# A change to a kernel

A Trainium2 kernel in Tile for eight cores. Each change is traced through the code before it is run; then its result is given, and at the end why.

## The inputs

From the reference program:

~~~python
D_MODEL = 1024
BATCH = 1
SEQ = 512
DEPTH = 1
D_MIX = D_MODEL
D_POOL = D_MIX // 2
D_CONV = D_MIX - D_POOL
POOL_WINDOWS = (2, 4, 8, 16)
N_POOL_GROUPS = len(POOL_WINDOWS)
POOL_GROUP_DIM = D_POOL // N_POOL_GROUPS
N_CONV_HEADS = 8
CONV_WIDTH = 3
D_IN_PROJ = D_POOL + 3 * D_CONV
N_EXPERTS = 32
TOP_K = 4
D_FF = D_MODEL
SWIGLU_LIMIT = 7.0
SWIGLU_ALPHA = 1.702
EXPERT_BLOCK = 128
PLE_DIM = 256
DEEPNORM_ALPHA = (2.0 * DEPTH) ** 0.25
DEEPNORM_BETA = (8.0 * DEPTH) ** -0.25
LN_EPS = 1e-5
kernel_name = "hybrid_pool_shortconv_moe_deepnorm"
_first_inputs = setup_float32
_narrow_inputs = setup_float32
~~~

The reference program's inputs, by name, type and shape, before any split over the cores:

~~~text
x: bfloat16 [1, 512, 1024]
p: bfloat16 [1, 1, 512, 256]
w_in: bfloat16 [1, 1024, 2048]
pool_mix: bfloat16 [1, 4, 128, 128]
pool_scale: bfloat16 [1, 512]
conv_w: bfloat16 [1, 3, 512]
w_out: bfloat16 [1, 1024, 1024]
ln1_g: bfloat16 [1, 1024]
ln1_b: bfloat16 [1, 1024]
router_w: bfloat16 [1, 1024, 32]
router_b: bfloat16 [1, 32]
w_gate_up: bfloat16 [1, 32, 1024, 2048]
b_gate_up: bfloat16 [1, 32, 2048]
w_down: bfloat16 [1, 32, 1024, 1024]
b_down: bfloat16 [1, 32, 1024]
ln2_g: bfloat16 [1, 1024]
ln2_b: bfloat16 [1, 1024]
ple_proj: bfloat16 [1, 256, 1024]
ple_gate_w: bfloat16 [1, 1024, 1024]
ple_gate_b: bfloat16 [1, 1024]
ln3_g: bfloat16 [1, 1024]
ln3_b: bfloat16 [1, 1024]
~~~

## The kernel

This version passes the check below.

~~~python
import numpy as np
import ml_dtypes
import concourse.bass as bass
import concourse.tile as tile
from concourse import mybir
BF = mybir.dt.bfloat16
F32 = mybir.dt.float32
ALU = mybir.AluOpType
ACTF = mybir.ActivationFunctionType
PSUM = bass.MemoryType.PSUM
SYNC = mybir.DependencyInfo(mybir.DependencyClass.Sync, mybir.DependencyReason.DATA)
AX = ("core_a", "core_b", "hbm")
ALPHA = 2.0 ** 0.25
S = 96
NE = 4
EPS = 1e-5
DEPTH = 5
def input_shard_spec():
    return {
        "w_gate_up": (None, AX, None, None),
        "b_gate_up": (None, AX, None),
        "w_down": (None, AX, None, None),
        "b_down": (None, AX, None),
    }
def _tables():
    bf = ml_dtypes.bfloat16
    ident = np.eye(128)
    t = np.arange(128)
    upper = (t[:, None] < t[None, :]).astype(np.float64)
    ones = np.ones((128, 128))
    sel = np.zeros((128, 4, 64))
    for p in range(128):
        for n in range(4):
            sel[p, n, n * 16 + p % 16] = 1.0
    avg = np.zeros((128, 128))
    for p in range(128):
        avg[p, p % 64] = 1.0 / 1024
        avg[p, p % 64 + 64] = 1.0 / 1024
    iota = np.broadcast_to(np.arange(S), (128, S))
    base = np.concatenate([ident, upper, ones, sel.reshape(128, 256), avg, iota], axis=1)
    pms = np.zeros((8, 128, 384))
    for r in range(8):
        w = (2, 4, 8, 16)[r // 2]
        pm = np.zeros((128, 3, 128))
        for tt in range(128):
            cnt = min(tt + 1, w)
            for k in range(w):
                if tt - k >= 0:
                    pm[tt - k, 0, tt] += 1.0 / cnt
                    pm[tt - k, 1, tt] += 1.0 / w
                else:
                    pm[tt - k + 128, 2, tt] += 1.0 / w
            pm[tt, 0, tt] -= 1.0
            pm[tt, 1, tt] -= 1.0
        pms[r] = pm.reshape(128, 384)
    return base.astype(bf), pms.astype(bf)
def kernel(tc, ins, outs):
    nc = tc.nc
    out = outs[0]
    cb_np, pm_np = _tables()
    cb_d = nc.inline_tensor(cb_np, name="cst_bf")
    pm_d = nc.inline_tensor(pm_np, name="cst_pool")
    x = ins["x"][0]
    w_in = ins["w_in"][0]
    w_out = ins["w_out"][0]
    wgu = ins["w_gate_up"][0]
    wdn = ins["w_down"][0]
    G8 = [list(range(8))]
    from contextlib import ExitStack
    with ExitStack() as st:
        wp = st.enter_context(tc.tile_pool(name="wring", bufs=12))
        cp = st.enter_context(tc.tile_pool(name="const", bufs=1))
        pp = st.enter_context(tc.tile_pool(name="psum", bufs=2, space=PSUM))
        recv1 = cp.tile([128, 4, 1024], BF, name="recv1")
        x1 = cp.tile([128, 2, 4, 512], BF, name="x1")
        gall = cp.tile([128, 4, 32], F32, name="gall")
        recv2 = cp.tile([128, 4, 1024], BF, name="recv2")
        every = cp.tile([128, 4, 1024], BF, name="every")
        cc = st.enter_context(tc.collective(
            replica_groups=G8, shared_outs=[recv1[:], x1[:], gall[:], recv2[:], every[:]], sems=8))
        sem = cc.sems
        pid = nc.partition_id()
        g = pid // 2
        chain = []
        def wdma(o, i):
            d = nc.sync.dma_start(out=o, in_=i)
            if len(chain) >= DEPTH:
                tc.add_manual_dep(d.ins, chain[-DEPTH].ins.name, SYNC, reason="throttle")
            chain.append(d)
            for _ in range(2 if len(chain) % 2 else 0):
                if pend:
                    nc.sync.dma_start(out=pend[0][0], in_=pend[0][1])
                    pend.pop(0)
            return d
        def after(i, *pre):
            for p_ in pre:
                tc.add_manual_dep(i.ins, p_.ins.name, SYNC, reason="order")
            return i
        stA = ExitStack()
        ap_ = stA.enter_context(tc.tile_pool(name="phaseA", bufs=1))
        xb = ap_.tile([128, 4, 1024], BF, name="xb")
        x_v = x.rearrange("(n p) d -> p n d", p=128)
        NCB = 768 + S
        cb = cp.tile([128, NCB], BF, name="cb")
        w_in_v = w_in.rearrange("(k p) (s c) -> p k s c", p=128, s=4)
        wi = {}
        for s_ in range(4):
            wi[s_] = ap_.tile([128, 8, 64], BF, name=f"wi{s_}")
        def wi_load(eng, s_):
            eng.dma_start(out=wi[s_][:], in_=w_in_v[:, :, s_, bass.ds(pid * 64, 64)])
        nc.scalar.dma_start(out=cb[:], in_=cb_d[:, :])
        nc.sync.dma_start(out=xb[:, 0:2], in_=x_v[:, 0:2])
        nc.sync.dma_start(out=xb[:, 2:4], in_=x_v[:, 2:4])
        wi_load(nc.scalar, 0)
        wi_load(nc.sync, 2)
        pm = ap_.tile([128, 3, 128], BF, name="pm")
        nc.scalar.dma_start(out=pm[:], in_=pm_d[bass.ds(pid, 1), :, :].squeeze(0).rearrange("p (i t) -> p i t", i=3))
        wi_load(nc.sync, 3)
        wi_load(nc.sync, 1)
        ident = cb[:, 0:128]
        upper = cb[:, 128:256]
        ones = cb[:, 256:384]
        vec1 = ap_.tile([4, 128], BF, name="vec1")
        cwv = ins["conv_w"][0][:, bass.ds(pid * 64, 64)]
        nc.gpsimd.dma_start(out=vec1[0:3, 0:64], in_=cwv)
        nc.gpsimd.dma_start(out=vec1[0:3, 64:128], in_=cwv)
        nc.gpsimd.dma_start(out=vec1[3:4, :], in_=ins["pool_scale"][:, bass.ds(g * 128, 128)])
        pmix = ap_.tile([64, 128], BF, name="pmix")
        nc.gpsimd.dma_start(out=pmix[:], in_=ins["pool_mix"][0].rearrange("g c d -> (g c) d")[bass.ds(pid * 64, 64), :])
        wo_p = ap_.tile([128, 1024], BF, name="wo_p")
        nc.sync.dma_start(out=wo_p[:], in_=w_out[bass.ds(g * 128, 128), :])
        wo_c = ap_.tile([128, 1024], BF, name="wo_c")
        for hh in range(2):
            nc.sync.dma_start(out=wo_c[64 * hh:64 * hh + 64, :], in_=w_out[bass.ds(pid * 64 + 512, 64), :])
        pend = []
        rw = ap_.tile([128, 8, 32], BF, name="rw")
        pend.append((rw[:], ins["router_w"][0].rearrange("(k p) e -> p k e", p=128)))
        vec = ap_.tile([80, 128], BF, name="vec")
        pend.append((vec[64:72, :], ins["ln1_g"][0].rearrange("(k c) -> k c", c=128)))
        pend.append((vec[72:80, :], ins["ln1_b"][0].rearrange("(k c) -> k c", c=128)))
        pend.append((vec[0:64, :], ins["b_gate_up"][0].rearrange("e (f c) -> (e f) c", c=128)))
        rb = ap_.tile([1, 32], BF, name="rb")
        pend.append((rb[:], ins["router_b"][:, :]))
        xo = cp.tile([128, 512], BF, name="xo")
        xo_v = x.rearrange("(n r j) d -> r n j d", n=4, r=8)
        for hh in range(2):
            pend.append((xo[64 * hh:64 * hh + 64, :], xo_v[bass.ds(pid, 1), :, :, 512 * hh:512 * hh + 512].squeeze(0)))
        bc = {}
        def bc_load(nm, pool=cp):
            t = pool.tile([128, 512], BF, name="bc_" + nm, bufs=1)
            bc[nm] = t
            return t[:], ins[nm][0].rearrange("(h f) -> h f", h=2).unsqueeze(1).to_broadcast([2, 64, 512])
        pend.append(bc_load("ln1_g"))
        pend.append(bc_load("ln1_b"))
        avgf = cp.tile([128, 128], F32, name="avgf")
        identf = cp.tile([128, 128], F32, name="identf")
        onesf = cp.tile([128, 64], F32, name="onesf")
        iota = cp.tile([128, S], F32, name="iota")
        mhalf = cp.tile([128, 1], F32, name="mhalf")
        nc.gpsimd.memset(onesf[:], 1.0)
        nc.gpsimd.memset(mhalf[:], -0.5)
        nc.gpsimd.tensor_copy(identf[:], ident)
        nc.gpsimd.tensor_copy(avgf[:], cb[:, 640:768])
        nc.gpsimd.tensor_scalar(iota[:], cb[:, 768:768 + S], -2000.0, None, ALU.add)
        gu_t, dn_t = {}, {}
        def load_gu(e, c):
            src = wgu[e].rearrange("(k p) (u f) -> p k u f", p=128, u=2)
            t = wp.tile([128, 8, 2, 256], BF, name="wch", tag="wch")
            gu_t[e, c] = t
            for u in range(2):
                for q in range(2):
                    wdma(t[:, 4 * q:4 * q + 4, u, :], src[:, 4 * q:4 * q + 4, u, 256 * c:256 * c + 256])
        def load_dn(e, d):
            src = wdn[e].rearrange("(f p) d -> p f d", p=128)
            t = wp.tile([128, 8, 512], BF, name="wch", tag="wch")
            dn_t[e, d] = t
            for q in range(4):
                wdma(t[:, 2 * q:2 * q + 2, :], src[:, 2 * q:2 * q + 2, 512 * d:512 * d + 512])
        for e in range(2):
            for c in range(4):
                load_gu(e, c)
            for d in range(2):
                load_dn(e, d)
        dumz = ap_.tile([128, 512], BF, name="dumz")
        nc.vector.memset(dumz[:], 0.0)
        wps = pp.tile([128, 512], F32, name="y", tag="y")
        for _ in range(8):
            nc.tensor.matmul(wps[:], dumz[:, 0:128], dumz[:], start=True, stop=True)
        xT = ap_.tile([128, 8, 514], BF, name="xT")
        nc.vector.memset(xT[:, :, 0:2], 0.0)
        for n in range(4):
            for q in range(2):
                ps = pp.tile([128, 4, 128], BF, name="tp", tag=("tp", "cmb")[q])
                for k in range(4):
                    kk = 4 * q + k
                    nc.tensor.transpose(ps[:, k, :], xb[:, n, 128 * kk:128 * kk + 128], ident)
                dst = xT[:, 4 * q:4 * q + 4, 2 + 128 * n:130 + 128 * n]
                if q == 0:
                    nc.vector.tensor_copy(dst, ps[:])
                else:
                    nc.scalar.copy(dst, ps[:])
        v_ps = pp.tile([128, 4, 64], F32, name="gu", tag="gu")
        for n in range(4):
            for k in range(8):
                vlast = nc.tensor.matmul(v_ps[:, n, :], xT[:, k, 2 + 128 * n:130 + 128 * n], wi[0][:, k, :], start=(k == 0), stop=(k == 7))
        ps = pp.tile([128, 4], BF, name="tp", tag="tp")
        after(nc.tensor.transpose(ps[:], vec1[:], ident[0:4, 0:4]), vlast)
        vc1 = ap_.tile([128, 4], F32, name="vc1")
        nc.vector.tensor_copy(vc1[:], ps[:])
        diag = ap_.tile([128, 3, 128], BF, name="diag")
        for q in range(3):
            nc.vector.tensor_scalar(diag[:, q, :], ident, vc1[:, q:q + 1], None, ALU.mult)
        v_sb = ap_.tile([128, 4, 64], BF, name="v_sb")
        nc.scalar.copy(v_sb[:], v_ps[:])
        def chan(dst, w, lo, cnt):
            for k in range(8):
                for hh in range(2):
                    nc.tensor.matmul(dst[64 * hh:64 * hh + 64, 0:cnt], w[:, k, :], xT[:, k, lo + 256 * hh:lo + 256 * hh + cnt], start=(k == 0), stop=(k == 7))
        c_ps = pp.tile([128, 258], F32, name="y", tag="y")
        chan(c_ps, wi[2], 0, 258)
        c_sb = ap_.tile([128, 258], F32, name="c_sb")
        nc.scalar.copy(c_sb[:], c_ps[:])
        d_ps = pp.tile([64, 4, 128], F32, name="cmb", tag="cmb")
        for n in range(4):
            nc.tensor.matmul(d_ps[:, n, :], v_sb[:, n, :], pm[:, min(n, 1), :], start=True, stop=(n == 0))
            if n:
                nc.tensor.matmul(d_ps[:, n, :], v_sb[:, n - 1, :], pm[:, 2, :], start=False, stop=True)
        vv_ps = pp.tile([128, 258], F32, name="y", tag="y")
        chan(vv_ps, wi[3], 0, 258)
        dT = ap_.tile([64, 4, 128], BF, name="dT")
        nc.scalar.copy(dT[:], d_ps[:])
        u_sb = ap_.tile([128, 258], BF, name="u_sb")
        nc.vector.tensor_mul(u_sb[:], vv_ps[:], c_sb[:])
        b_ps = pp.tile([128, 256], F32, name="gu", tag="gu")
        chan(b_ps, wi[1], 2, 256)
        yp_ps = pp.tile([128, 512], F32, name="cmb", tag="cmb")
        nc.tensor.matmul(yp_ps[:], pmix[:], dT[:].rearrange("c n t -> c (n t)"), start=True, stop=True)
        yP = ap_.tile([128, 512], BF, name="yP")
        nc.scalar.activation(yP[:], yp_ps[:], ACTF.Copy, scale=vc1[:, 3:4])
        cv_ps = pp.tile([128, 256], F32, name="tp", tag="tp")
        for k in range(3):
            nc.tensor.matmul(cv_ps[:], diag[:, k, :], u_sb[:, k:256 + k], start=(k == 0), stop=(k == 2))
        b_sb = ap_.tile([128, 256], F32, name="b_sb")
        nc.vector.tensor_copy(b_sb[:], b_ps[:])
        yC = ap_.tile([128, 256], BF, name="yC")
        nc.vector.tensor_mul(yC[:], cv_ps[:], b_sb[:])
        snd1 = ap_.tile([128, 2, 4, 512], BF, name="snd1")
        for d in range(2):
            sl = slice(512 * d, 512 * d + 512)
            for pr in range(2):
                two = []
                for hh in range(2):
                    n = pr + 2 * hh
                    ps = pp.tile([128, 512], F32, name="gu", tag=("gu", "y")[hh])
                    two.append((n, hh, ps))
                    nc.tensor.matmul(ps[:], yP[:, 128 * n:128 * n + 128], wo_p[:, sl], start=True, stop=False)
                for n, hh, ps in two:
                    nc.tensor.matmul(ps[:], yC[64 * hh:64 * hh + 64, 128 * pr:128 * pr + 128], wo_c[64 * hh:64 * hh + 64, sl], start=False, stop=True)
                for n, hh, ps in two:
                    if hh == 0:
                        nc.vector.tensor_copy(snd1[:, d, n, :], ps[:])
                    else:
                        nc.scalar.copy(snd1[:, d, n, :], ps[:])
            cc.remote_dma_broadcast_einops(recv1[:, :, sl], snd1[:, d], remote_sem=sem[d], rearrange="R (S j) n f -> S (R j) n f")
            cc.wait_inc(sem[d], 16, acquire=[recv1[:, :, sl]])
        ps = pp.tile([128, 80], BF, name="tp", tag="tp")
        nc.tensor.transpose(ps[:], vec[:], ident[0:80, 0:80])
        vcol = cp.tile([128, 80], F32, name="vcol")
        nc.vector.tensor_copy(vcol[:], ps[:])
        rwg = ap_.tile([128, 8, 32], F32, name="rwg")
        nc.vector.tensor_tensor(rwg[:], rw[:], vcol[:, 64:72].unsqueeze(2).to_broadcast([128, 8, 32]), ALU.mult)
        rwb = ap_.tile([128, 8, 32], F32, name="rwb")
        nc.vector.tensor_tensor(rwb[:], rw[:], vcol[:, 72:80].unsqueeze(2).to_broadcast([128, 8, 32]), ALU.mult)
        rbf = ap_.tile([1, 32], F32, name="rbf")
        nc.vector.tensor_copy(rbf[:], rb[:])
        cps = pp.tile([64, 2, 32], F32, name="tp", tag="tp")
        for k in range(8):
            nc.tensor.matmul(cps[:, 0, :], onesf[:, 0:64], rwg[:, k, :], start=(k == 0), stop=(k == 7))
        for k in range(8):
            nc.tensor.matmul(cps[:, 1, :], onesf[:, 0:64], rwb[:, k, :], start=(k == 0), stop=False)
        nc.tensor.matmul(cps[:, 1, :], onesf[0:1, 0:64], rbf[:], start=False, stop=True)
        c10 = ap_.tile([64, 2, 32], F32, name="c10")
        nc.vector.tensor_copy(c10[:], cps[:])
        dum = ap_.tile([64, 1], F32, name="dum")
        nc.scalar.activation(dum[:], c10[:, 0, 0:1], ACTF.Exp)
        def gather_own(recv):
            zp = pp.tile([128, 512], F32, name="cmb", tag="cmb")
            for hh in range(2):
                for n in range(4):
                    nc.tensor.matmul(zp[64 * hh:64 * hh + 64, :], cb[:, 384 + 64 * n:448 + 64 * n], recv[:, n, 512 * hh:512 * hh + 512], start=(n == 0), stop=(n == 3))
            return zp
        def zbuf(pool, nm):
            z = pool.tile([128, 513], F32, name=nm, bufs=1)
            nc.gpsimd.memset(z[:, 512:513], float(np.sqrt(512 * EPS)))
            return z
        def ln(pool, z, s2, gb, bb, outs_):
            nc.vector.tensor_scalar(s2[:, 2:3], s2[:, 0:1], -1.0, None, ALU.mult)
            sq = pool.tile([128, 513], BF, name="sq", tag="sq", bufs=1)
            nc.scalar.activation(sq[:], z[:], ACTF.Square, accum_out=s2[:, 1:2])
            mp = pp.tile([128, 3], F32, name="tp", tag="tp")
            mp_i = nc.tensor.matmul(mp[:], avgf[:], s2[:], start=True, stop=True)
            var = pool.tile([128, 1], F32, name="var", tag="var")
            nc.vector.tensor_scalar(var[:], mp[:, 0:1], mp[:, 2:3], mp[:, 1:2], ALU.mult, ALU.add)
            rstd = pool.tile([128, 1], F32, name="rstd", tag="rstd")
            nc.gpsimd.tensor_tensor(rstd[:], var[:], mhalf[:], ALU.pow)
            zg = pool.tile([128, 512], F32, name="zg", tag="zg", bufs=1)
            nc.vector.scalar_tensor_tensor(zg[:], z[:, 0:512], mp[:, 0:1], gb[:], ALU.subtract, ALU.mult)
            for o, cols in outs_:
                nc.vector.scalar_tensor_tensor(o[:, cols], zg[:, cols], rstd[:], bb[:, cols], ALU.mult, ALU.add)
            return mp, rstd, zg, mp_i
        lo, hi, full = slice(0, 256), slice(256, 512), slice(0, 512)
        def warm(cnt):
            wps = pp.tile([128, 512], F32, name="gu", tag="gu")
            for _ in range(cnt):
                nc.tensor.matmul(wps[:], cb[:, 0:128], cb[:, 0:512], start=True, stop=True)
        z = zbuf(ap_, "z")
        warm(8)
        zp = gather_own(recv1)
        s2 = cp.tile([128, 3], F32, name="s2a")
        nc.vector.scalar_tensor_tensor(z[:, 0:512], xo[:], ALPHA, zp[:], ALU.mult, ALU.add, accum_out=s2[:, 0:1])
        zT = []
        for q in range(2):
            ztp = pp.tile([128, 2, 128], F32, name="y", tag="y")
            for j in range(2):
                jj = 2 * q + j
                nc.tensor.transpose(ztp[:, j, :], z[:, 128 * jj:128 * jj + 128], identf[:])
            zTq = ap_.tile([128, 2, 128], F32, name=f"zT{q}")
            zT.append(zTq)
            nc.vector.tensor_copy(zTq[:], ztp[:])
        x1b = ap_.tile([128, 512], BF, name="x1b")
        x1f = cp.tile([128, 512], F32, name="x1f")
        ms, rstd, zg, _ = ln(ap_, z, s2, bc["ln1_g"], bc["ln1_b"], [])
        lp = pp.tile([64, 32], F32, name="gu", tag="gu")
        order = [0, 1, 4, 5, 2, 3, 6, 7]
        for k in order:
            nc.tensor.matmul(lp[:], zT[k % 4 // 2][:, k % 2, 64 * (k // 4):64 * (k // 4) + 64], rwg[:, k, :], start=(k == 0), stop=(k == 7))
        t1 = ap_.tile([64, 32], F32, name="t1")
        nc.vector.scalar_tensor_tensor(t1[:], c10[:, 0, :], ms[0:64, 2:3], lp[:], ALU.mult, ALU.add)
        lg = ap_.tile([64, 32], F32, name="lg")
        nc.vector.scalar_tensor_tensor(lg[:], t1[:], rstd[0:64, :], c10[:, 1, :], ALU.mult, ALU.add)
        mx = ap_.tile([64, 8], F32, name="mx")
        nc.vector.max(mx[:], lg[:])
        nm = ap_.tile([64, 1], F32, name="nm")
        nm_i = nc.vector.tensor_scalar(nm[:], mx[:, 0:1], -1.0, None, ALU.mult)
        ex = ap_.tile([64, 32], F32, name="ex")
        nc.scalar.activation(ex[:], lg[:], ACTF.Exp, bias=nm[:])
        dum2 = ap_.tile([64, 1], F32, name="dum2")
        nc.scalar.activation(dum2[:], ex[:, 0:1], ACTF.Sigmoid)
        after(nc.vector.scalar_tensor_tensor(x1b[:], zg[:], rstd[:], bc["ln1_b"][:], ALU.mult, ALU.add), nm_i)
        ssum = ap_.tile([64, 1], F32, name="ssum")
        exm = ap_.tile([64, 32], F32, name="exm")
        nc.vector.scalar_tensor_tensor(exm[:], lg[:], mx[:, 3:4], ex[:], ALU.is_ge, ALU.mult, accum_out=ssum[:])
        rs = ap_.tile([64, 1], F32, name="rs")
        nc.vector.reciprocal(rs[:], ssum[:])
        gown = ap_.tile([64, 32], F32, name="gown")
        gown_i = nc.vector.tensor_scalar(gown[:], exm[:], rs[:], None, ALU.mult)
        cc.remote_dma_broadcast_einops(gall[:], gown[:], remote_sem=sem[3], repeat="R (n j) f -> S (R j) n f", sizes={"n": 4})
        cc.remote_dma_broadcast_einops(x1[:], x1b[:], remote_sem=sem[2], repeat="R (h n j) f -> S (R j) h n f", sizes={"n": 4, "h": 2})
        cc.wait_inc(sem[3], 16, acquire=[gall[:]])
        cc.wait_inc(sem[2], 16, acquire=[x1[:]])
        vpid = nc.vector.partition_id()
        gl = cp.tile([128, 4, NE], F32, name="gl")
        nc.vector.tensor_copy(gl[:], gall[:, :, bass.ds(vpid * NE, NE)])
        ml = cp.tile([128, 4, NE], BF, name="ml")
        nc.vector.tensor_scalar(ml[:], gl[:], 0.0, None, ALU.is_gt)
        po_ps = pp.tile([128, 4, NE], F32, name="y", tag="y")
        for n in range(4):
            for i in range(n):
                nc.tensor.matmul(po_ps[:, n, :], ones, ml[:, i, :], start=(i == 0), stop=False)
            nc.tensor.matmul(po_ps[:, n, :], upper, ml[:, n, :], start=(n == 0), stop=True)
        tot_ps = pp.tile([128, NE], F32, name="gu", tag="gu")
        for n in range(4):
            po_last = nc.tensor.matmul(tot_ps[:], ones, ml[:, n, :], start=(n == 0), stop=(n == 3))
        wps = pp.tile([128, 512], F32, name="cmb", tag="cmb")
        for _ in range(5):
            after(nc.tensor.matmul(wps[:], cb[:, 0:128], cb[:, 0:512], start=True, stop=True), po_last)
        pm_ = cp.tile([128, 4, NE], F32, name="pm_")
        nc.vector.scalar_tensor_tensor(pm_[:], ml[:], -2000.0, po_ps[:], ALU.mult, ALU.add)
        Sd = cp.tile([128, NE, 4, S], BF, name="Sd")
        Gt = cp.tile([128, NE, 512], BF, name="Gt")
        def mk_Sd(e, *pre, dst=None, pos=None):
            dst = Sd[:, e] if dst is None else dst
            pos = pm_ if pos is None else pos
            after(nc.vector.tensor_tensor(dst, iota[:].unsqueeze(1).to_broadcast([128, 4, S]),
                                          pos[:, :, e:e + 1].to_broadcast([128, 4, S]), ALU.is_equal), *pre)
        def mk_Gt(e, *pre, src=None, dst=None):
            src = Sd[:, e] if src is None else src
            dst = Gt[:, e] if dst is None else dst
            Sg = sp.tile([128, 4, S + 1], BF, name="Sg", tag="Sg")
            after(nc.vector.tensor_tensor(Sg[:, :, 0:S], src, gl[:, :, e:e + 1].to_broadcast([128, 4, S]), ALU.mult), *pre)
            nc.vector.tensor_copy(Sg[:, :, S:S + 1], gl[:, :, e:e + 1])
            ps = pp.tile([128, 4, 128], BF, name="tp", tag="tp")
            for n in range(4):
                nc.tensor.transpose(ps[0:S + 1, n, :], Sg[:, n, :], ident)
            nc.scalar.copy(dst[0:S + 1].rearrange("p (n t) -> p n t", n=4), ps[0:S + 1])
        mk_Sd(0)
        over = cp.tile([1, 2], F32, name="over")
        flag = cp.tile([1, 1], mybir.dt.int32, name="flag")
        nc.vector.tensor_reduce(over[:, 0:1], tot_ps[0:1, :], mybir.AxisListType.X, ALU.max)
        nc.vector.tensor_scalar(flag[:], over[:, 0:1], S + 0.5, None, ALU.is_gt)
        after(nc.vector.scalar_tensor_tensor(x1f[:], zg[:], rstd[:], bc["ln1_b"][:], ALU.mult, ALU.add), gown_i)
        stA.close()
        sp = st.enter_context(tc.tile_pool(name="phaseB", bufs=2, reuse_waits="tile"))
        ysb = sp.tile([128, NE, 1024], BF, name="ysb", bufs=1)
        nc.gpsimd.dma_start(out=ysb[96:97, :, :], in_=ins["b_down"][:, :, :])
        for nm in ("ln2_g", "ln2_b", "ln3_g", "ln3_b"):
            o_, i_ = bc_load(nm, sp)
            nc.gpsimd.dma_start(out=o_, in_=i_)
        pgb = cp.tile([1, 1024], BF, name="pgb")
        nc.gpsimd.dma_start(out=pgb[:], in_=ins["ple_gate_b"][:, :])
        pown = cp.tile([64, 256], BF, name="pown")
        nc.gpsimd.dma_start(out=pown[:], in_=ins["p"][0, 0].rearrange("(n r j) d -> r n j d", n=4, r=8)[bass.ds(pid, 1)].squeeze(0))
        acc = sp.tile([128, 2, 4, 512], BF, name="acc", bufs=1)
        snd2 = sp.tile([128, 2, 4, 512], BF, name="snd2", bufs=1)
        nc.gpsimd.memset(acc[:], 0.0)
        def gather(src):
            xbT = sp.tile([128, 8, S], BF, name="xbT", tag="xbT")
            for q in range(2):
                ps = pp.tile([128, 4, S], F32, name="gu", tag="gu")
                for k in range(4):
                    for n in range(4):
                        nc.tensor.matmul(ps[:, k, :], x1[:, q, n, 128 * k:128 * k + 128], src[:, n, :], start=(n == 0), stop=(n == 3))
                if q == 0:
                    nc.scalar.copy(xbT[:, 0:4, :], ps[:])
                else:
                    ev = nc.vector.tensor_copy(xbT[:, 4:8, :], ps[:])
            return xbT, ev
        def swiglu(e, c, wt, xbT, hT):
            bias = vcol[:, 16 * e:16 * e + 16].rearrange("p (u f) -> p u f", u=2)
            ps = pp.tile([128, 2, 2, S], F32, name="gu", tag="gu")
            for u in range(2):
                for f in range(2):
                    for k in range(8):
                        nc.tensor.matmul(ps[:, u, f, :], wt[:, k, u, 128 * f:128 * f + 128], xbT[:, k, :], start=(k == 0), stop=(k == 7))
            tb = sp.tile([128, 2, 2, S], BF, name="tb", tag="tb")
            nc.vector.tensor_tensor(tb[:], ps[:], bias[:, :, 2 * c:2 * c + 2].unsqueeze(3).to_broadcast([128, 2, 2, S]), ALU.add)
            gt = sp.tile([128, 2, S], BF, name="gt", tag="gt")
            nc.vector.tensor_scalar(gt[:], tb[:, 0], 7.0, None, ALU.min)
            sg = sp.tile([128, 2, S], BF, name="sg", tag="sg")
            nc.scalar.activation(sg[:], gt[:], ACTF.Sigmoid, scale=1.702)
            ut = sp.tile([128, 2, S], BF, name="ut", tag="ut")
            nc.vector.tensor_scalar(ut[:], tb[:, 1], 7.0, -7.0, ALU.min, ALU.max)
            nc.vector.tensor_mul(gt[:], gt[:], sg[:])
            nc.vector.scalar_tensor_tensor(hT[:, 2 * c:2 * c + 2, :], ut[:], 1.0, gt[:], ALU.add, ALU.mult)
        def down(hT, wt, dst):
            ps = pp.tile([128, 512], F32, name="y", tag="y")
            for f in range(8):
                nc.tensor.matmul(ps[0:S, :], hT[:, f, :], wt[:, f, :], start=(f == 0), stop=(f == 7))
            nc.scalar.copy(dst, ps[0:S, :])
        rv = nc.values_load(flag[:], min_val=0, max_val=1, skip_runtime_bounds_check_because="the result of a comparison is 0 or 1")
        with tc.If(rv != 0):
            pos2 = sp.tile([128, 4, NE], F32, name="pos2", bufs=1)
            nc.vector.tensor_copy(pos2[:], pm_[:])
            with tc.For_i(0, (512 - 1) // S, 1):
                nc.vector.tensor_scalar(pos2[:], pos2[:], float(-S), None, ALU.add)
                stg = snd2[:].rearrange("p d n f -> p (d n f)")
                for e in range(NE):
                    Sd2 = sp.tile([128, 4, S], BF, name="Sd2", bufs=1)
                    Gt2 = sp.tile([128, 512], BF, name="Gt2", bufs=1)
                    y2 = sp.tile([128, 1024], BF, name="y2", bufs=1)
                    mk_Sd(e, dst=Sd2[:], pos=pos2)
                    mk_Gt(e, src=Sd2[:], dst=Gt2)
                    xbT, _ = gather(Sd2)
                    hT = sp.tile([128, 8, S], BF, name="hT", tag="hT")
                    src = wgu[e].rearrange("(k p) (u f) -> p k u f", p=128, u=2)
                    gus = stg.rearrange("p (k u f) -> p k u f", k=8, u=2)
                    for c in range(4):
                        for u in range(2):
                            nc.sync.dma_start(out=gus[:, :, u, :], in_=src[:, :, u, 256 * c:256 * c + 256])
                        swiglu(e, c, gus, xbT, hT)
                    dns = stg.rearrange("p (f d) -> p f d", f=8)
                    for d in range(2):
                        nc.sync.dma_start(out=dns, in_=wdn[e].rearrange("(f p) d -> p f d", p=128)[:, :, 512 * d:512 * d + 512])
                        down(hT, dns, y2[0:S, 512 * d:512 * d + 512])
                        for n in range(4):
                            ps = pp.tile([128, 512], F32, name="cmb", tag="cmb")
                            nc.tensor.matmul(ps[:], Gt2[0:S, 128 * n:128 * n + 128], y2[0:S, 512 * d:512 * d + 512], start=True, stop=True)
                            nc.vector.tensor_add(acc[:, d, n, :], ps[:], acc[:, d, n, :])
        for e in range(2, NE):
            for c in range(4):
                load_gu(e, c)
            for d in range(2):
                load_dn(e, d)
        pg_t = []
        pg_v = ins["ple_gate_w"][0].rearrange("(k p) d -> p k d", p=128)
        plep = wp.tile([128, 2, 1024], BF, name="wch", tag="wch")
        wdma(plep[:], ins["ple_proj"][0].rearrange("(k p) d -> p k d", p=128))
        def load_pg(q, *pre):
            t = wp.tile([128, 4, 1024], BF, name="wch", tag="wch")
            pg_t.append(t)
            for qq in range(2):
                after(wdma(t[:, 2 * qq:2 * qq + 2, :], pg_v[:, 4 * q + 2 * qq:4 * q + 2 * qq + 2, :]), *pre)
        def combine(es, d):
            sl = slice(512 * d, 512 * d + 512)
            last = es[-1] == NE - 1
            for n in range(4):
                ps = pp.tile([128, 512], F32, name="cmb", tag=("gu", "cmb")[n % 2] if last else "cmb")
                seq = [(Gt[0:S + 1, ee, 128 * n:128 * n + 128], ysb[0:S + 1, ee, sl]) for ee in es]
                if last and n % 2 == 0:
                    seq.insert(0, (ident, acc[:, d, n, :]))
                for i, (a_, b_) in enumerate(seq):
                    nc.tensor.matmul(ps[:], a_, b_, start=(i == 0), stop=(i == len(seq) - 1))
                if not last:
                    i_ = nc.vector.tensor_add(acc[:, d, n, :], ps[:], acc[:, d, n, :])
                elif n % 2 == 0:
                    i_ = nc.scalar.copy(snd2[:, d, n, :], ps[:])
                else:
                    i_ = nc.vector.tensor_add(snd2[:, d, n, :], ps[:], acc[:, d, n, :])
            return i_
        xbT, ev = gather(Sd[:, 0])
        for e in range(NE):
            hT = sp.tile([128, 8, S], BF, name="hT", tag="hT")
            if e < NE - 1:
                mk_Sd(e + 1, ev)
            mk_Gt(e, ev)
            for c in range(4):
                swiglu(e, c, gu_t[e, c], xbT, hT)
                if e == 3 and c < 2:
                    combine((0, 1, 2), c)
            if e < NE - 1:
                xbT, ev = gather(Sd[:, e + 1])
            for d in range(2):
                down(hT, dn_t[e, d], ysb[0:S, e, 512 * d:512 * d + 512])
        load_pg(0)
        for d in range(2):
            i_ = combine((3,), d)
            sl = slice(512 * d, 512 * d + 512)
            cc.remote_dma_broadcast_einops(recv2[:, :, sl], snd2[:, d], remote_sem=sem[4 + d], rearrange="R (S j) n f -> S (R j) n f")
            cc.wait_inc(sem[4 + d], 16, acquire=[recv2[:, :, sl]])
        load_pg(1, i_)
        ps = pp.tile([128, 2, 64], BF, name="tp", tag="tp")
        for k in range(2):
            nc.tensor.transpose(ps[:, k, :], pown[:, 128 * k:128 * k + 128], ident[0:64, 0:64])
        pT = cp.tile([128, 2, 64], BF, name="pT")
        nc.vector.tensor_copy(pT[:], ps[:])
        ps = pp.tile([128, 512], F32, name="gu", tag="gu")
        for k in range(2):
            for hh in range(2):
                nc.tensor.matmul(ps[64 * hh:64 * hh + 64, :], pT[:, k, :], plep[:, k, 512 * hh:512 * hh + 512], start=(k == 0), stop=(k == 1))
        ple = sp.tile([128, 512], BF, name="ple", bufs=1)
        nc.vector.tensor_copy(ple[:], ps[:])
        gps = pp.tile([128, 512], F32, name="gu", tag="gu")
        for hh in range(2):
            nc.tensor.matmul(gps[64 * hh:64 * hh + 64, :], ones[0:1, 0:64], pgb[0:1, 512 * hh:512 * hh + 512], start=True, stop=False)
        z2 = zbuf(sp, "z2")
        zp = gather_own(recv2)
        s2b = sp.tile([128, 3], F32, name="s2b", bufs=1)
        nc.vector.scalar_tensor_tensor(z2[:, 0:512], x1f[:], ALPHA, zp[:], ALU.mult, ALU.add, accum_out=s2b[:, 0:1])
        x2b = sp.tile([128, 512], BF, name="x2b", bufs=1)
        x2f = sp.tile([128, 512], F32, name="x2f", bufs=1)
        *_, mp_i = ln(sp, z2, s2b, bc["ln2_g"], bc["ln2_b"], [(x2b, lo), (x2b, hi), (x2f, full)])
        wps = pp.tile([128, 512], F32, name="y", tag="y")
        for _ in range(4):
            after(nc.tensor.matmul(wps[:], cb[:, 0:128], cb[:, 0:512], start=True, stop=True), mp_i)
        x2T = sp.tile([128, 4, 128], BF, name="x2T", bufs=1)
        for q in range(2):
            ps = pp.tile([128, 2, 128], BF, name="tp", tag="tp")
            for j in range(2):
                jj = 2 * q + j
                nc.tensor.transpose(ps[:, j, :], x2b[:, 128 * jj:128 * jj + 128], ident)
            nc.scalar.copy(x2T[:, 2 * q:2 * q + 2, :], ps[:])
        order = [0, 1, 4, 5, 2, 3, 6, 7]
        for k in order:
            for hh in range(2):
                nc.tensor.matmul(gps[64 * hh:64 * hh + 64, :], x2T[:, k % 4, 64 * (k // 4):64 * (k // 4) + 64], pg_t[k // 4][:, k % 4, 512 * hh:512 * hh + 512], start=False, stop=(k == 7))
        sgm = sp.tile([128, 512], F32, name="sgm", bufs=1)
        for cols in (lo, hi):
            nc.scalar.activation(sgm[:, cols], gps[:, cols], ACTF.Sigmoid)
            nc.vector.tensor_mul(sgm[:, cols], sgm[:, cols], ple[:, cols])
        w3 = zbuf(sp, "w3")
        s2c = sp.tile([128, 3], F32, name="s2c", bufs=1)
        nc.vector.scalar_tensor_tensor(w3[:, 0:512], x2f[:], ALPHA, sgm[:], ALU.mult, ALU.add, accum_out=s2c[:, 0:1])
        o = sp.tile([128, 512], BF, name="o", bufs=1)
        ln(sp, w3, s2c, bc["ln3_g"], bc["ln3_b"], [(o, full)])
        o_v = out[0].rearrange("(n p) d -> p n d", p=128)
        for hh in range(2):
            sl = slice(512 * hh, 512 * hh + 512)
            cc.remote_dma_broadcast_einops(every[:, :, sl], o[64 * hh:64 * hh + 64, :], remote_sem=sem[6 + hh], repeat="R (n j) f -> S (R j) n f", sizes={"n": 4})
            cc.wait_inc(sem[6 + hh], 16, acquire=[every[:, :, sl]])
            (nc.sync, nc.scalar)[hh].dma_start(out=o_v[:, :, sl], in_=every[:, :, sl])
~~~

## The check

Each version is built for the chip and then run in the instruction-level simulator with its race detector on. The run must end, and the outputs must be finite and agree with the reference within bounds. A version can fail by a data race, a semaphore race, a deadlock, NaN or inf, wrong values, a read of memory that it has not written, or a refusal by the build. The simulator fills memory that was never written with NaN and refuses most reads of bytes that still belong to an earlier tile. Tile gives a tile its slot at its first write; tiles of one tag take their slots in the order in which the code first writes them, while other ready work may be reordered; a deadlock over slots is found when the kernel is built.

## Change 1, to the kernel above

~~~diff
--- before.py
+++ after.py
@@ -11,7 +11,7 @@
 SYNC = mybir.DependencyInfo(mybir.DependencyClass.Sync, mybir.DependencyReason.DATA)
 AX = ("core_a", "core_b", "hbm")
 ALPHA = 2.0 ** 0.25
-S = 96
+S = 48
 NE = 4
 EPS = 1e-5
 DEPTH = 5
~~~

### Trace

1. The diff has one hunk: `S = 96` becomes `S = 48`. It alters the table `iota` and `NCB = 768 + S`, tiles `cb`, `iota`, `Sd`, `Sg`, `xbT`, `hT`, `tb`, `gt`, `sg`, `ut`, the PSUM tiles of `gather` and `swiglu`, the partition ranges `0:S` and `0:S + 1` in `mk_Gt`, `down` and `combine`, the flag threshold, and the trip count `(512 - 1) // S`. Tags, semaphores and remote transfers are untouched.

2. Constants. `base` has 128+128+128+256+128+48 = 816 columns, and `NCB` is 816, so `nc.scalar.dma_start(out=cb[:], in_=cb_d[:, :])` matches. `iota` reads `cb[:, 768:816]`, which that DMA writes. The warm-up matmuls of `warm` read `cb[:, 0:512]`, inside the tile. Shapes agree.

3. PSUM sizes. `gather` uses [128, 4, 48] fp32 = 768 bytes, and `swiglu` [128, 2, 2, 48] = 768 bytes, each below a 2 KiB bank. Accumulation groups run one after another over disjoint columns in both. SBUF tiles only shrink, so space is no concern.

4. Does the smaller capacity lose tokens? 512 tokens times 4 choices over 32 experts average 64 per expert, above 48. The flag compares the largest total with `S + 0.5` = 48.5, so on average load the `tc.If(rv != 0)` branch is entered. Trips: 511 // 48 = 10. With `iota` = s − 2000 and `pm_` = po − 2000 for a routed token, the main pass matches po 0..47; trip 0, after one subtraction of 48, matches po 48..95; trip 4 matches 240..287; trip 9 matches 480..527, past 511. An unrouted token has at least 0 − 480, far from −2000, so it never matches. Every rank is covered once.

5. Branch contents. `gus` views `snd2` as 8·2·256 = 4096 elements, and `dns` as 8·512 = 4096, both independent of S. `down` fills `y2[0:48]`; the matmul reads `Gt2[0:48]` and `y2[0:48]`. `mk_Gt` writes `Gt2[0:49]`. No unwritten row is read. `acc` is set by `nc.gpsimd.memset(acc[:], 0.0)` first. The branch omits the down bias, which the main pass must therefore supply for all tokens.

6. That bias rides on an extra row. `mk_Gt` puts the gate in `Sg[:, :, S:S + 1]`, column 48, and the transposes write PSUM rows 0..48; `nc.scalar.copy(dst[0:S + 1]...` puts the gate in `Gt` row 48. `combine` multiplies `Gt[0:S + 1, ee, ...]` by `ysb[0:S + 1, ee, sl]`, rows 0..48. Who writes `ysb` row 48?

7. Writers of `ysb`: `down(hT, dn_t[e, d], ysb[0:S, e, ...])` writes rows 0..47. The other is `nc.gpsimd.dma_start(out=ysb[96:97, :, :], in_=ins["b_down"][:, :, :])`, with a literal 96. At S = 96 that row was `S`; now it lands on partition 96, which nothing reads. No memset covers `ysb`. Row 48 is never written under this tile.

8. First reading: at e = 3, c = 0, `combine((0, 1, 2), 0)` issues a matmul with `ysb[0:49, 0, 0:512]` as moving operand, K = 49. Row 48 is in the contraction, so it feeds every output element. `ysb` is first written after `stA.close()`, in pool `phaseB`, so its bytes can be those of `xb` or other phaseA tiles, or untouched ones. Stale bytes are refused by the simulator, and untouched ones are NaN; both are reads of memory not written for this tile.

9. Does something stop it before? Compute operands start at partition 0 as before, and a stop of 49 only sets the active rows; a DMA to partition 96 lies inside a 128-row tile. The wring's 12 slots hold experts 0 and 1, and the branch allocates none, so its loop adds no slot wait there. No build objection follows from the printed lines.

10. Weighing: the unwritten row 48 of `ysb` is read on every schedule and every core, by the first `combine`. NaN in the outputs or a lost bias would only be consequences of that same read. The forecast is failure by a read of unwritten or stale memory.

Verdict before the run: it reads memory that it has not written, or goes out of bounds (chance of passing: 2 in 100).

### Result

The version read memory that it had not written, or went out of bounds.

~~~text
concourse.bass_interp.WorkerFailure: Worker process crashed during simulation: 1 (exit code 1), 2 (exit code 1), 3 (exit code 1), 4 (exit code 1), 5 (exit code 1), 6 (exit code 1), 7 (exit code 1), 8 (exit code 1)
Worker 1 raised RuntimeError: Attempt to read data for sbuf tensor ysb_602 (id: 90) accessed memory that's potentially conflicting with
- xb_121 (line 101, id: 11)
(The other workers' errors are in this exception's `raised`, and on stderr.)
~~~

## Trying a fix

Steps 6 to 8 already found this fault. The message's `ysb_602` is the tile whose row 48 `combine` reads through `ysb[0:S + 1, ee, sl]`, and `xb_121`, line 101, is the phaseA tile whose bytes remain there. The bias load must follow `S`, which serves all readers at once.

~~~diff
--- before.py
+++ after.py
@@ -403,5 +403,5 @@
         sp = st.enter_context(tc.tile_pool(name="phaseB", bufs=2, reuse_waits="tile"))
         ysb = sp.tile([128, NE, 1024], BF, name="ysb", bufs=1)
-        nc.gpsimd.dma_start(out=ysb[96:97, :, :], in_=ins["b_down"][:, :, :])
+        nc.gpsimd.dma_start(out=ysb[S:S + 1, :, :], in_=ins["b_down"][:, :, :])
         for nm in ("ln2_g", "ln2_b", "ln3_g", "ln3_b"):
             o_, i_ = bc_load(nm, sp)
~~~

The load now writes partition 48, beside rows 0 to 47 from `down`, so `ysb[0:S + 1]` is complete and each routed token gets its down bias once. A DMA may start at partition 48, and no space or count changes. The remaining risk is the overflow branch, which average load 64 against 48 now makes run with ten trips: its ranks cover every token once, but its loop or its bf16 sums in `acc` could hide a second fault. A pass is likely. Chance of passing: 88 in 100.

The patched version passed the check.

The pass confirms that the 49-row contraction now reads written rows only; the patched version was not run on a chip. The patch cures the fault, restores only the dependence of the `combine` matmuls on the bias load that the kernel had at S = 96, and keeps the capacity of 48 whole. It gives up nothing, and the printed lines show no other literal 96 tied to `S` that needs mending. The result does not print which cores entered the overflow branch, so the ten trips on any given core are expected from the average load, not shown.

## Why change 1 failed

The check's statement gives the rule: most reads of bytes that still belong to an earlier tile are refused. Before the change the literal row of the bias load equalled `S`, so the writer met its readers by coincidence of value.

On a chip (not run) the matmul would multiply the gates by leftover `xb` data in place of the bias, giving wrong values without an error.

The trace in hindsight. Steps 6 to 8 decided it. Step 8 left open whether the bytes were stale or untouched; the message settles that they were stale, from a tile the step had named. Recounted and right: 816 columns, 768 bytes, 10 trips, trip 9 covering 480 to 527, 4096 elements. The message names no instruction, so the placing at e = 3, c = 0 stays likely. The patched version passed, so no second fault was hidden behind the first in this check.

To carry over. When a tile-size constant changes, search for literals equal to its old value, and check that the writer of each extra row, such as a bias row at index `S`, moves with the readers.
